# A change to a kernel

A Trainium2 kernel in Tile. Each change is traced through the code before it is run; then its result is given, and at the end why.

## The inputs

From the reference program:

~~~python
D_MODEL = 1024
BATCH = 1
SEQ = 512
DEPTH = 2
GRID_W = 64
CTX_LEN = 256
EPS = 1e-6
N_MOD = 6
HEAD_DIM = 64
N_Q_HEADS = D_MODEL // 128
N_KV_HEADS = N_Q_HEADS // 4
Q_GROUP = N_Q_HEADS // N_KV_HEADS
Q_W = N_Q_HEADS * HEAD_DIM
KV_W = N_KV_HEADS * HEAD_DIM
Q_BLOCK = 128
ROPE_THETA = 10000.0
ROPE_AXIS_DIM = HEAD_DIM // 2
ROPE_FREQS = ROPE_AXIS_DIM // 2
GMLP_CHUNK = 128
GMLP_GROUPS = 4
GMLP_WIDTH = D_MODEL // 2
GMLP_GROUP_W = GMLP_WIDTH // GMLP_GROUPS
GLA_HEADS = 4
GLA_QK_W = D_MODEL // 4
GLA_V_W = D_MODEL // 2
GLA_DK = GLA_QK_W // GLA_HEADS
GLA_DV = GLA_V_W // GLA_HEADS
GLA_RANK = 16
GLA_TAU = 16.0
GLA_CHUNK = 64
FFN_HIDDEN = 128 * ((8 * D_MODEL // 3 + 127) // 128)
CONV_WIDTH = 3
IN_SPLITS = (GMLP_WIDTH, GMLP_WIDTH, Q_W, KV_W, KV_W, GLA_QK_W, GLA_QK_W, GLA_V_W, GLA_RANK, GLA_RANK, GLA_V_W, D_MODEL, D_MODEL, D_MODEL)
IN_WIDTH = sum(IN_SPLITS)
kernel_name = "hybrid_gated_branch_diffusion_block"
~~~

The reference program's inputs, by name, type and shape:

~~~text
x: float32 [1, 512, 1024]
c: float32 [1, 1024]
ctx: float32 [1, 256, 1024]
c_ctx: float32 [1024]
w_ada: float32 [2, 1024, 6144]
b_ada: float32 [2, 6144]
norm1_g: float32 [2, 1024]
norm2_g: float32 [2, 1024]
w_in: float32 [2, 1024, 6432]
q_norm_g: float32 [2, 64]
k_norm_g: float32 [2, 64]
gmlp_norm_g: float32 [2, 512]
w_spatial: float32 [2, 4, 128, 128]
b_spatial: float32 [2, 4, 128]
w_alpha2: float32 [2, 2, 16, 256]
b_alpha: float32 [2, 2, 256]
gla_norm_g: float32 [2, 512]
w_br_a: float32 [2, 512, 1024]
w_br_b: float32 [2, 512, 1024]
w_br_c: float32 [2, 512, 1024]
w_out: float32 [2, 1024, 1024]
w_ffn_up: float32 [2, 1024, 5632]
conv_w: float32 [2, 3, 5632]
conv_b: float32 [2, 5632]
w_ffn_down: float32 [2, 2816, 1024]
final_norm_g: float32 [1024]
~~~

## The kernel

This version passes the check below.

~~~python
import math
from contextlib import ExitStack
import numpy as np
import concourse.bass as bass
import concourse.tile as tile
from concourse import mybir
from concourse._compat import with_exitstack
F32 = mybir.dt.float32
F32R = mybir.dt.float32r
I32 = mybir.dt.int32
AF = mybir.ActivationFunctionType
ALU = mybir.AluOpType
PSUM = bass.MemoryType.PSUM
P = 128
D = 1024
KT = 8
TX = 512
TC = 256
TA = TX + TC
EPS = 1e-6
HID = 2816
NH = HID // P
GELU_C = 0.7978845608028654
GELU_A = 0.044715
RS2 = 0.7071067811865476
SWAP = [(i + 16) % 32 for i in range(32)]
C_N1, C_N2, C_BADA, C_QG, C_QGP, C_KG, C_KGP, C_GMG, C_BAL, C_GLG, C_CW, C_CB = (
    0, 8, 16, 64, 65, 66, 67, 68, 72, 76, 80, 80 + 132)
C_LAYER = 80 + 132 + 44
C_FNG = 2 * C_LAYER
C_EPS = C_FNG + 8
C_EPS4 = C_EPS + 1
NCV = C_EPS + 2
FB_W = (416, 512, 256)
@with_exitstack
def hybrid_kernel(ctx: ExitStack, tc: tile.TileContext, A: dict, out: bass.AP):
    nc = tc.nc
    V, S, G, TE = nc.vector, nc.scalar, nc.gpsimd, nc.tensor
    cnt = [0]
    ph = ["init"]
    pace = [None, None]
    def opened(name, bufs=1, **kw):
        cm = tc.tile_pool(name=name, bufs=bufs, **kw)
        return cm, cm.__enter__()
    def close(cm):
        cm.__exit__(None, None, None)
    def T(pl, shape, tag, dt=F32, bufs=None):
        cnt[0] += 1
        return pl.tile(shape, dt, tag=tag, name=f"{ph[0]}__{tag}_{cnt[0]}", **({} if bufs is None else {"bufs": bufs}))
    cp = ctx.enter_context(tc.tile_pool(name="const", bufs=1))
    wp = ctx.enter_context(tc.tile_pool(name="w", bufs=1))
    tp = ctx.enter_context(tc.tile_pool(name="tmp", bufs=1))
    hp = ctx.enter_context(tc.tile_pool(name="h", bufs=1))
    def tmp(w=TA, dt=F32):
        return T(tp, [P, w], "t", dt, bufs=4)
    def ftmp(w=TA, dt=F32):
        return T(tp, [P, w], "f", dt, bufs=2)
    ident = T(cp, [P, P], "ident")
    G.dma_start(out=ident, in_=A["ident"])
    cv = T(cp, [P, NCV], "cv")
    G.dma_start(out=cv, in_=A["cvec"])
    ones = T(cp, [P, 3, P], "ones")
    G.dma_start(out=ones, in_=A["ones"])
    mods = [T(cp, [P, 48, 2], f"mods{l}") for l in range(2)]
    amod = T(cp, [P, 8, 2], "amod")
    def wload(src, n=D):
        raw = T(wp, [P, D], "wr", bufs=4)
        nc.sync.dma_start(out=raw[:, :n], in_=src)
        return raw
    def ada_load(pl, src, nb):
        w = T(pl, [P, D], "wa", bufs=nb)
        nc.sync.dma_start(out=w, in_=src)
        return w
    def ada_tile(pl, cond, l, j, nb=2):
        w = ada_load(pl, A["w_ada"][l, j], nb)
        for i in range(2):
            junk = T(pl, [P, D], "junk", dt=mybir.dt.bfloat16, bufs=1)
            V.scalar_tensor_tensor(junk, w, 1.0, cond[:, i, :], ALU.mult, ALU.mult, accum_out=mods[l][:, j, i:i + 1])
    def ada(pl, cond, l, chunks, nb=2):
        for ch in chunks:
            for kt in range(KT):
                old, ph[0] = ph[0], f"ada{l}"
                with tc.issue_after(pace[0].ins):
                    ada_tile(pl, cond, l, ch * 8 + kt, nb)
                    if kt == KT - 1:
                        ada_bias(l, ch)
                ph[0] = old
                yield
    def first_mod(psf, k):
        raw = ada_load(condp, A["w_ada0"][k], 6)
        ps = T(psf, [P, 512], "fb")
        for q in range(KT):
            TE.matmul(out=ps[0:2, 0:P], lhsT=condT[:, 0, q, :], rhs=raw[:, q * P:(q + 1) * P],
                      start=(q == 0), stop=(q == KT - 1))
        ada_tile(condp, cond, 0, 8 + k, 6)
        b = C_BADA
        m = mods[0]
        V.tensor_tensor(out=m[:, 8 + k, :], in0=m[:, 8 + k, :], in1=cv[:, b + 8 + k:b + 9 + k].to_broadcast([P, 2]), op=ALU.add)
        V.scalar_tensor_tensor(amod[:, k, :], m[:, 8 + k, :], 1.0, cv[:, C_N1 + k:C_N1 + k + 1].to_broadcast([P, 2]),
                               ALU.add, ALU.mult)
        shr = T(xin, [2, P], "shr", bufs=2)
        S.copy(out=shr, in_=ps[0:2, 0:P])
        yield
        TE.transpose(ps[:, 256:258], shr, ident[0:2, 0:2])
        V.tensor_tensor(out=m[:, k, :], in0=ps[:, 256:258], in1=cv[:, b + k:b + k + 1].to_broadcast([P, 2]), op=ALU.add)
        yield
    def ada_bias(l, ch):
        c0 = l * C_LAYER + C_BADA + ch * 8
        m = mods[l][:, ch * 8:ch * 8 + 8, :]
        V.tensor_tensor(out=m, in0=m, in1=cv[:, c0:c0 + 8].unsqueeze(2).to_broadcast([P, 8, 2]), op=ALU.add)
    def drain(gen, n=None):
        while n is None or n > 0:
            if next(gen, "end") == "end":
                return
            if n is not None:
                n -= 1
    def ranges(W):
        return [(0, 0, TX)] if W == TX else [(0, 0, TX), (1, TX, TA)]
    def colmm(ps, lhsT, rhs, W):
        for _, a, b in ranges(W):
            TE.matmul(out=ps[:, a:b], lhsT=lhsT, rhs=rhs[:, a:b], start=True, stop=True)
    def rstd_of(ps, n):
        y0 = tmp()
        S.activation(y0[:, :n], ps, AF.Abs_reciprocal_sqrt, bias=cv[:, C_EPS:C_EPS + 1])
        y2 = tmp()
        S.activation(y2[:, :n], y0[:, :n], AF.Square, scale=RS2)
        V.scalar_tensor_tensor(y2[:, :n], ps, EPS, y2[:, :n], ALU.add, ALU.mult)
        V.scalar_tensor_tensor(y0[:, :n], y2[:, :n], 1.5, y0[:, :n], ALU.subtract, ALU.mult, reverse0=True)
        return y0
    def acc_sq(ss, first, x):
        n = x.shape[-1]
        if first:
            S.activation(ss[:, :n], x, AF.Square)
        else:
            sq = tmp()
            S.activation(sq[:, :n], x, AF.Square)
            V.tensor_tensor(out=ss[:, :n], in0=ss[:, :n], in1=sq[:, :n], op=ALU.add)
    def norm_r(ss, n, psb, tag):
        ps = T(psb, [P, 512], tag)
        TE.matmul(out=ps[:, :n], lhsT=ones[:, 0, :], rhs=ss[:, :n], start=True, stop=True)
        return rstd_of(ps[:, :n], n)
    def htiles():
        return ([T(hp, [P, TA], "hh", F32R, bufs=8) for _ in range(KT)],
                [T(hp, [P, TA], "hl", F32R, bufs=8) for _ in range(KT)])
    def set_amod(l, gcol, scale_ch):
        c = l * C_LAYER + gcol
        V.scalar_tensor_tensor(amod, mods[l][:, scale_ch * 8:scale_ch * 8 + 8, :], 1.0,
                               cv[:, c:c + 8].unsqueeze(2).to_broadcast([P, 8, 2]), ALU.add, ALU.mult)
    def h_tile(l, x, k, rg, r, shift_ch, h):
        i, a, b = rg
        n = b - a
        t = tmp()
        sh = mods[l][:, shift_ch * 8 + k, i:i + 1]
        hi, lo = h[0][k][:, a:b], h[1][k][:, a:b]
        V.scalar_tensor_tensor(t[:, :n], x[:, a:b], amod[:, k, i:i + 1], r[:, :n], ALU.mult, ALU.mult)
        S.activation(hi, t[:, :n], AF.Identity, bias=sh)
        V.scalar_tensor_tensor(lo, t[:, :n], sh, hi.bitcast(F32), ALU.add, ALU.subtract)
    def split(hi, lo, src):
        S.copy(out=hi, in_=src)
        return V.tensor_tensor(out=lo, in0=src, in1=hi.bitcast(F32), op=ALU.subtract)
    def wsplit(raw, n):
        wh = T(wp, [P, 512], "wh", F32R, bufs=4)
        wl = T(wp, [P, 512], "wl", F32R, bufs=4)
        pace[1] = split(wh[:, :n], wl[:, :n], raw)
        return wh, wl
    def wsplits(raw, K):
        return [wsplit(raw[:, k0 * P:min(k0 + 4, K) * P], min(4, K - k0) * P) for k0 in range(0, K, 4)]
    def mm3(ps, w, k, K, hi, lo, rg):
        c = (k % 4) * P
        a_h, a_l = w[k // 4][0][:, c:c + P], w[k // 4][1][:, c:c + P]
        f, e = (k == 0), (k == K - 1)
        for _, a, b in rg:
            TE.matmul(out=ps[:, a:b], lhsT=a_h, rhs=hi[k][:, a:b], start=f, stop=False)
            TE.matmul(out=ps[:, a:b], lhsT=a_h, rhs=lo[k][:, a:b], start=False, stop=False)
        for _, a, b in rg:
            TE.matmul(out=ps[:, a:b], lhsT=a_l, rhs=hi[k][:, a:b], start=False, stop=e)
    def mtile_g(psb, raw, K, hi, lo, rg):
        ps = T(psb, [P, 1024], "big")
        if isinstance(rg, int):
            rg = ranges(rg)
        w = wsplits(raw, K)
        for k in range(K):
            mm3(ps, w, k, K, hi, lo, rg)
            if k % 2 == 1 and k < K - 1:
                yield
        return ps
    def mtile(*a):
        g = mtile_g(*a)
        while True:
            try:
                next(g)
            except StopIteration as e:
                return e.value
    def gelu2(dst, ps, t):
        S.activation(t, ps, AF.Square)
        V.scalar_tensor_tensor(t, t, 1.0 / GELU_A, ps, ALU.add, ALU.mult)
        S.activation(t, t, AF.Tanh, scale=GELU_C * GELU_A)
        V.scalar_tensor_tensor(dst, t, 1.0, ps, ALU.add, ALU.mult)
    spill, xsp = A["spill"], A["xsp"]
    ph[0] = "start"
    cond_cm, condp = opened("cond0")
    x_cm, xin = opened("xin")
    condT = T(xin, [P, 2, KT, 2], "condT")
    nc.sync.dma_start(out=condT[:, 0], in_=A["condT"])
    xres = []
    for k in range(KT):
        t = T(xin, [P, TA], "xin", bufs=8)
        nc.sync.dma_start(out=t, in_=A["xc"][:, k, :])
        xres.append(t)
    S.activation(condT[:, 1], condT[:, 0], AF.Tanh, scale=0.5)
    V.scalar_tensor_tensor(condT[:, 0], condT[:, 1], 1.0, condT[:, 0], ALU.add, ALU.mult)
    V.tensor_scalar(out=condT[:, 0], in0=condT[:, 0], scalar1=0.5, scalar2=None, op0=ALU.mult)
    h = htiles()
    psf_cm, psf = opened("psf0", bufs=8, space=PSUM)
    cond = T(condp, [P, 2, D], "cond")
    onef = T(xin, [P, P], "onef")
    G.memset(onef, 1.0)
    for i in range(2):
        for q0 in (0, 4):
            pc = T(psf, [P, 512], "fb")
            for q in range(q0, q0 + 4):
                dg = T(xin, [P, P], "dg", bufs=8)
                V.tensor_scalar(out=dg, in0=ident, scalar1=condT[:, 0, q, i:i + 1], scalar2=None, op0=ALU.mult)
                TE.matmul(out=pc[:, (q - q0) * P:(q - q0 + 1) * P], lhsT=onef, rhs=dg, start=True, stop=True)
            S.copy(out=cond[:, i, q0 * P:(q0 + 4) * P], in_=pc)
    nc.sync.dma_start(out=A["csp"], in_=cond[0:1])
    sss = [T(psf, [P, 512], "fb") for _ in range(2)]
    for k in range(KT):
        sq = tmp()
        S.activation(sq, xres[k], AF.Square)
        for i, a, b in ranges(TA):
            TE.matmul(out=sss[i][:, :b - a], lhsT=ones[:, 0, :], rhs=sq[:, a:b], start=(k == 0), stop=(k == KT - 1))
    rr = []
    for l in range(2):
        W = TA if l == 0 else TX
        ntx = 6 if l == 0 else 4
        lc = l * C_LAYER
        hh, hl = h
        ph[0] = f"L{l}fb"
        def h_next(k, rg):
            h_tile(l, xres[k], k, rg, rr[rg[0]], 0, h)
        vs_cm, vsp = opened("vst%d" % l, side="right")
        vst = [T(vsp, [P, 256], "vst", F32R, bufs=6) for _ in range(6)]
        qgs = T(vsp, [P, 2], "qgs")
        V.tensor_scalar(out=qgs, in0=cv[:, lc + C_QG:lc + C_QG + 2], scalar1=0.125, scalar2=None, op0=ALU.mult)
        gv_cm, gvp = opened("gv%d" % l, side="right")
        gv = [T(gvp, [P, 512], "gv", bufs=6) for _ in range(6)]
        atok = [T(gvp, [P, 32], "atok", bufs=6) for _ in range(6)]
        al_cm, alp = opened("al%d" % l, side="right")
        wsp = T(alp, [P, 4, P], "wsp")
        G.dma_start(out=wsp, in_=A["wsp"][l])
        bsp = T(alp, [P, 4, P], "bsp")
        G.dma_start(out=bsp, in_=A["bsp"][l])
        v2 = [T(alp, [P, 512], "v2", bufs=6) for _ in range(ntx)]
        ssv = T(alp, [P, 24], "ssv")
        def v_part(ps, tok):
            t = tmp()
            gelu2(v2[tok], ps, t[:, :512])
            for g in range(4):
                j = ftmp()
                S.activation(j[:, :P], v2[tok][:, g * P:(g + 1) * P], AF.Square,
                             accum_out=ssv[:, tok * 4 + g:tok * 4 + g + 1])
        if l == 1:
            psf_cm, psf = opened("psf1", bufs=8, space=PSUM)
        order = (0, 1, 2) if l == 0 else (1, 0, 2)
        for gi in order:
            n = FB_W[gi]
            toks = range(ntx if gi == 1 else 6)
            begin = gi == order[0]
            if begin and l == 0:
                ada0 = ada(condp, cond, 0, (2,), 6)
                rr = [rstd_of(sss[i][:, :b - a], b - a) for i, a, b in ranges(TA)]
                fm = [first_mod(psf, k) for k in range(KT)]
                next(fm[0])
                next(fm[1])
                next(fm[0])
            if gi == 2:
                for tk in toks:
                    a, b = tk * P, (tk + 1) * P
                    ps = T(psf, [P, 512], "fb")[:, :n]
                    for k in range(KT):
                        wh, wl = [w_[:, (k % 2) * n:(k % 2 + 1) * n] for w_ in w[k // 2]]
                        TE.matmul(out=ps, lhsT=hh[k][:, a:b], rhs=wh, start=(k == 0), stop=False)
                        TE.matmul(out=ps, lhsT=hh[k][:, a:b], rhs=wl, start=False, stop=False)
                        TE.matmul(out=ps, lhsT=hl[k][:, a:b], rhs=wh, start=False, stop=(k == 7))
                    if tk % 2:
                        S.copy(out=gv[tk][:, 256:512], in_=ps)
                    else:
                        V.tensor_copy(out=gv[tk][:, 256:512], in_=ps)
                continue
            pss = [T(psf, [P, 512], "fb")[:, :n] for _ in toks]
            for k in range(KT):
                if k % 2 == 0:
                    raw = wload(A["w_fb%d" % gi][l, :, k * n:(k + 2) * n], 2 * n)
                if begin and l == 0:
                    if k < 6:
                        next(fm[k + 2])
                    if k < 7:
                        next(fm[k + 1])
                    for rg in ranges(W):
                        h_next(k, rg)
                elif gi == 0 and l == 1:
                    h_next(k, (1, TX, TA))
                wh, wl = wsplit(raw[:, (k % 2) * n:(k % 2 + 1) * n], n)
                if begin and l == 1 and k == 4:
                    rr.append(norm_r(sss[1], TC, psf, "fb"))
                for tk in toks:
                    a, b = tk * P, (tk + 1) * P
                    TE.matmul(out=pss[tk], lhsT=hh[k][:, a:b], rhs=wh[:, :n], start=(k == 0), stop=False)
                    TE.matmul(out=pss[tk], lhsT=hh[k][:, a:b], rhs=wl[:, :n], start=False, stop=False)
                    TE.matmul(out=pss[tk], lhsT=hl[k][:, a:b], rhs=wh[:, :n], start=False, stop=(k == 7))
                pace[0] = pace[1]
                if l == 0 and gi == 1:
                    drain(ada0, 1)
                if l == 1 and k % 2 == 0:
                    drain(ada1, 1)
            if gi == 0:
                close(x_cm)
            if order.index(gi) == 1:
                w = []
                for k in range(0, KT, 4):
                    w += wsplits(wload(A["w_fb2"][l, :, k * FB_W[2]:(k + 4) * FB_W[2]]), KT)
            for tk in toks:
                ps = pss[tk]
                if gi == 0:
                    S.copy(out=atok[tk], in_=ps[:, 128:160])
                    v4 = vst[tk].rearrange("p (a b) -> p a b", b=64)
                    src = ps[:, 0:128].rearrange("p (a b) -> p a b", b=64)
                    split(v4[:, 0:4:3, :], v4[:, 1:3, :], src)
                    V.tensor_copy(out=gv[tk][:, 0:256], in_=ps[:, 160:416])
                else:
                    v_part(ps, tk)
        close(psf_cm)
        if l == 0:
            close(cond_cm)
        psb_cm, psb = opened("psb%d" % l, bufs=3, space=PSUM)
        psm_cm, psm = opened("psm%d" % l, bufs=2, space=PSUM)
        yp_cm, yp = opened("y%d" % l)
        def ytile():
            return T(yp, [P, W], "y", F32R, bufs=12), T(yp, [P, W], "y", F32R, bufs=12)
        ph[0] = f"L{l}gla"
        yc_h, yc_l = [], []
        gla_cm, gp = opened("gla%d" % l)
        a1T = T(gp, [32, TA], "a1T")
        w2 = T(gp, [32, 4, P], "w2")
        G.dma_start(out=w2, in_=A["w2"][l])
        amask = T(gp, [P, 2, P], "amask", I32)
        G.dma_start(out=amask, in_=A["amask"])
        smask = T(gp, [P, TA], "smask", mybir.dt.bfloat16)
        G.memset(smask, 1.0)
        G.memset(smask[:, ::64], 0.0)
        at = T(psb, [P, 1024], "big")
        for tk in range(6):
            TE.transpose(at[0:32, tk * P:(tk + 1) * P], atok[tk], ident)
        S.copy(out=a1T, in_=at[0:32, :TA])
        def gla_decay(pair):
            ep, em, dcs = [], [], []
            for hd in (2 * pair, 2 * pair + 1):
                pz = T(psb, [P, 1024], "big")
                colmm(pz, w2[:, hd, :], a1T, TA)
                ba = cv[:, lc + C_BAL + hd:lc + C_BAL + hd + 1]
                e_ = T(gp, [P, TA], "E+", bufs=3)
                z_ = T(gp, [P, TA], "E-", bufs=3)
                S.activation(e_, pz[:, :TA], AF.Abs, bias=ba)
                V.tensor_scalar(out=z_, in0=pz[:, :TA], scalar1=ba, scalar2=0.0, op0=ALU.add, op1=ALU.min)
                S.activation(e_, e_, AF.Exp, scale=-1.0)
                ep.append(e_)
                em.append(z_)
            for z_, e_ in zip(em, ep):
                S.activation(e_, e_, AF.Ln, bias=1.0)
            for z_, e_ in zip(em, ep):
                V.tensor_tensor(out=z_, in0=z_, in1=e_, op=ALU.subtract)
                V.tensor_tensor_scan(z_[0:64], smask[0:64], z_[0:64], 0.0, ALU.mult, ALU.add)
                V.tensor_tensor_scan(z_[64:128, ::-1], smask[64:128], z_[64:128, ::-1], 0.0, ALU.mult, ALU.add)
                S.activation(e_, z_, AF.Exp, scale=1.0 / 16)
                S.activation(z_, z_, AF.Exp, scale=-1.0 / 16)
                dec = T(gp, [P, 12], "dec", bufs=4)
                e3 = e_.rearrange("p (c j) -> p c j", j=64)
                V.tensor_copy(out=dec[0:64], in_=e3[0:64, :, 63])
                V.tensor_copy(out=dec[64:128], in_=e3[64:128, :, 0])
                dcs.append(dec)
            return ep, em, dcs
        first = gla_decay(0)
        ph[0] = f"L{l}gmlp"
        rv = T(alp, [P, 24], "rv")
        rw = T(alp, [P, 24], "rw")
        n4 = ntx * 4
        V.tensor_scalar(out=ssv[:, :n4], in0=ssv[:, :n4], scalar1=1.0 / P, scalar2=4 * EPS, op0=ALU.mult, op1=ALU.add)
        S.activation(rv[:, :n4], ssv[:, :n4], AF.Abs_reciprocal_sqrt)
        S.activation(rw[:, :n4], rv[:, :n4], AF.Square, scale=RS2)
        V.tensor_tensor(out=rw[:, :n4], in0=rw[:, :n4], in1=ssv[:, :n4], op=ALU.mult)
        V.scalar_tensor_tensor(rv[:, :n4], rw[:, :n4], 1.5, rv[:, :n4], ALU.subtract, ALU.mult, reverse0=True)
        for tk in range(ntx):
            V.tensor_tensor(out=v2[tk].rearrange("p (g c) -> p g c", c=P), in0=v2[tk].rearrange("p (g c) -> p g c", c=P),
                            in1=rv[:, tk * 4:tk * 4 + 4].unsqueeze(2).to_broadcast([P, 4, P]), op=ALU.mult)
        ya_h, ya_l = [], []
        def gmlp_u(g):
            pu = mtile(psb, wload(A["w_u"][l, g]), KT, hh, hl, W)
            u2 = tmp()
            t = tmp()
            gelu2(u2[:, :W], pu[:, :W], t[:, :W])
            return u2
        def gmlp_f(g, u2):
            pf = T(psb, [P, 1024], "big")
            for tk in range(ntx):
                TE.matmul(out=pf[:, tk * P:(tk + 1) * P], lhsT=v2[tk][:, g * P:(g + 1) * P], rhs=wsp[:, g, :],
                          start=True, stop=True)
            f = ftmp()
            V.scalar_tensor_tensor(f[:, :W].rearrange("p (n i) -> p n i", i=P), pf[:, :W].rearrange("p (n i) -> p n i", i=P),
                                   cv[:, lc + C_GMG + g:lc + C_GMG + g + 1],
                                   bsp[:, g, :].unsqueeze(1).to_broadcast([P, ntx, P]), ALU.mult, ALU.add)
            V.scalar_tensor_tensor(f[:, :W], f[:, :W], 0.5, u2[:, :W], ALU.mult, ALU.mult)
            hi, lo = ytile()
            split(hi, lo, f[:, :W])
            ya_h.append(hi)
            ya_l.append(lo)
        prev = None
        for g in range(4):
            u2 = gmlp_u(g)
            if prev is not None:
                gmlp_f(g - 1, prev)
            prev = u2
        gmlp_f(3, prev)
        close(al_cm)
        def merge(name, step, gate, yh, yl, mo=None, side=None):
            for m in range(8):
                if side is not None:
                    drain(*side)
                old, ph[0] = ph[0], f"L{l}{name}"
                pg = yield from mtile_g(psb, wload(A["w_g"][l, gate * 8 + m]), KT, hh, hl, W)
                ph[0] = f"L{l}{name}"
                th = ftmp()
                S.activation(th[:, :W], pg[:, :W], AF.Tanh, scale=0.5)
                ph[0] = old
                yield
                old, ph[0] = ph[0], f"L{l}{name}"
                if m % 2 == 0:
                    raw = wload(A["w_br"][l, gate * 4 + m // 2])
                py = mtile(psb, raw[:, (m % 2) * 512:(m % 2 + 1) * 512], 4, yh, yl, W)
                pace[0] = V.scalar_tensor_tensor(th[:, :W], th[:, :W], 1.0, py[:, :W], ALU.add, ALU.mult)
                if step > 0:
                    pv = T(mo[0], [P, W], "pv", bufs=1)
                    nc.sync.dma_start(out=pv[:, :W], in_=spill[m, :, :W])
                    V.tensor_tensor(out=th[:, :W], in0=th[:, :W], in1=pv[:, :W], op=ALU.add)
                if step < 2:
                    nc.sync.dma_start(out=spill[m, :, :W], in_=th[:, :W])
                else:
                    hi = T(mo[0], [P, W], "m", F32R, bufs=16)
                    lo = T(mo[0], [P, W], "m", F32R, bufs=16)
                    S.activation(hi, th[:, :W], AF.Identity, scale=0.5)
                    V.scalar_tensor_tensor(lo, th[:, :W], 0.5, hi.bitcast(F32), ALU.mult, ALU.subtract)
                    mo[1].append(hi)
                    mo[2].append(lo)
                ph[0] = old
                yield
        fill = merge("mga", 0, 0, ya_h, ya_l, None, None if l == 0 else (ada1, 1))
        ph[0] = f"L{l}gla"
        gb_cm, gb = opened("glb%d" % l, side="right")
        zb = []
        for i in range(2):
            z = T(gb, [P, 4, P], f"zb{i}")
            G.memset(z, 0.0)
            zb.append(z)
        def gla_pair(pair, dk):
            ep, em, dcs = dk
            pq = mtile(psb, wload(A["w_gq"][l, pair]), KT, hh, hl, W)
            qin, kin = ep, em
            for i in range(2):
                for d in range(2):
                    q_ = ep[i][d * 64:d * 64 + 64, :W]
                    V.scalar_tensor_tensor(q_, pq[i * 64:i * 64 + 64, :W], 0.125, q_, ALU.mult, ALU.mult)
            pk = mtile(psb, wload(A["w_gk"][l, pair]), KT, hh, hl, TA)
            kst = []
            for i in range(2):
                for d in range(2):
                    k_ = em[i][d * 64:d * 64 + 64]
                    V.tensor_tensor(out=k_, in0=pk[i * 64:i * 64 + 64, :TA], in1=k_, op=ALU.mult)
                ks = tmp()
                V.tensor_tensor(out=ks.rearrange("p (c j) -> p c j", j=64),
                                in0=kin[i].rearrange("p (c j) -> p c j", j=64),
                                in1=dcs[i].unsqueeze(2).to_broadcast([P, 12, 64]), op=ALU.mult)
                kst.append(ks)
            yield
            kt_, sl, am_ = [], [], [[], []]
            def attend(i):
                for t0, t1 in ((0, 4), (4, 6))[:len(ranges(W))]:
                    n_ = t1 - t0
                    for d in range(2):
                        pa = T(psm, [P, 512], "sm")
                        for tk in range(t0, t1):
                            a, b = tk * P, (tk + 1) * P
                            TE.matmul(out=pa[:, (tk - t0) * P:(tk - t0 + 1) * P],
                                      lhsT=kin[i][d * 64:d * 64 + 64, a:b], rhs=qin[i][d * 64:d * 64 + 64, a:b],
                                      start=True, stop=True)
                        V.copy_predicated(zb[d][:, :n_, :], amask[:, d, :].unsqueeze(1).to_broadcast([P, n_, P]),
                                          pa[:, :n_ * P].rearrange("p (t i) -> p t i", i=P))
                    am = T(gb, [P, n_, P], f"am{t0}", bufs=2)
                    V.tensor_tensor(out=am, in0=zb[0][:, :n_, :], in1=zb[1][:, :n_, :], op=ALU.add)
                    am_[i] += [am[:, j, :] for j in range(n_)]
            for i in range(2):
                pt = T(psb, [P, 1024], "big")
                for tk in range(6):
                    TE.transpose(pt[:, tk * P:(tk + 1) * P], kst[i][:, tk * P:(tk + 1) * P], ident)
                ktok = T(gb, [P, TA], "ktok", bufs=2)
                S.copy(out=ktok, in_=pt[:, :TA])
                kt_.append(ktok)
                sall = T(gb, [P, 12, P], "sall", bufs=2)
                G.memset(sall[0:64, 8, :], 0.0)
                G.memset(sall[64:128, 11, :], 0.0)
                sl.append(sall)
            attend(0)
            yield
            def useg(i, cs_):
                ho = (2 * pair + i) * P
                pu = []
                for par in range(2):
                    pb = T(psm, [P, 512], "sm")
                    for n_, c in enumerate(cs_[par::2]):
                        TE.matmul(out=pb[:, n_ * P:(n_ + 1) * P],
                                  lhsT=kt_[i][par * 64:par * 64 + 64, (c // 2) * P:(c // 2 + 1) * P],
                                  rhs=gv[c // 2][par * 64:par * 64 + 64, ho:ho + P], start=True, stop=True)
                    pu.append(pb)
                return pu
            def step(i, pu, c0, r0, c, cn):
                n_ = (c - c0) // 2
                V.scalar_tensor_tensor(sl[i][r0:r0 + 64, cn, :], sl[i][r0:r0 + 64, c, :], dcs[i][r0:r0 + 64, c:c + 1],
                                       pu[c % 2][r0:r0 + 64, n_ * P:(n_ + 1) * P], ALU.mult, ALU.add)
            def ctx_states(i):
                pu = useg(i, [8, 9, 10, 11])
                for c, cn, c_, cn_ in ((8, 9, 11, 10), (9, 10, 10, 9), (10, 11, 9, 8), (11, 0, 8, 7)):
                    step(i, pu, 8, 0, c, cn)
                    step(i, pu, 8, 64, c_, cn_)
            def x_states(i):
                pu = useg(i, list(range(8)))
                for j in range(7):
                    step(i, pu, 0, 0, j, j + 1)
                    step(i, pu, 0, 64, 7 - j, 6 - j)
            def outp(i):
                hd = 2 * pair + i
                ho = hd * P
                po = T(psb, [P, 1024], "big")
                for tk in range(ntx):
                    TE.matmul(out=po[:, tk * P:(tk + 1) * P], lhsT=gv[tk][:, ho:ho + P], rhs=am_[i][tk],
                              start=True, stop=False)
                    for cc in range(2):
                        c = 2 * tk + cc
                        TE.matmul(out=po[:, c * 64:c * 64 + 64], lhsT=sl[i][:, c, :],
                                  rhs=qin[i][:, c * 64:c * 64 + 64], start=False, stop=(cc == 1))
                sq = tmp()
                S.activation(sq[:, :W], po[:, :W], AF.Square)
                o_s = qin[i]
                V.tensor_scalar(out=o_s[:, :W], in0=po[:, :W], scalar1=cv[:, lc + C_GLG + hd:lc + C_GLG + hd + 1],
                                scalar2=None, op0=ALU.mult)
                return sq
            def onorm(i, sq):
                p2 = T(psb, [P, 1024], "big")
                colmm(p2, ones[:, 2, :], sq, W)
                r = rstd_of(p2[:, :W], W)
                V.tensor_tensor(out=qin[i][:, :W], in0=qin[i][:, :W], in1=r[:, :W], op=ALU.mult)
            def ogate(i):
                hd = 2 * pair + i
                pr = mtile(psb, wload(A["w_r"][l, hd]), KT, hh, hl, W)
                o_s, th = qin[i], kin[i]
                S.activation(th[:, :W], pr[:, :W], AF.Tanh, scale=0.5)
                V.scalar_tensor_tensor(th[:, :W], th[:, :W], 1.0, pr[:, :W], ALU.add, ALU.mult)
                V.scalar_tensor_tensor(o_s[:, :W], o_s[:, :W], 0.5, th[:, :W], ALU.mult, ALU.mult)
                hi, lo = ytile()
                split(hi, lo, o_s[:, :W])
                yc_h.append(hi)
                yc_l.append(lo)
            ctx_states(0)
            yield
            attend(1)
            x_states(0)
            yield
            ctx_states(1)
            yield
            sq0 = outp(0)
            x_states(1)
            yield
            onorm(0, sq0)
            sq1 = outp(1)
            ogate(0)
            onorm(1, sq1)
            ogate(1)
        for pair in range(2):
            dk = first if pair == 0 else gla_decay(1)
            if pair == 1:
                drain(fill, 4)
            for _ in gla_pair(pair, dk):
                drain(fill, 4)
        drain(fill)
        close(gla_cm)
        close(gb_cm)
        close(gv_cm)
        ph[0] = f"L{l}att"
        yb_h, yb_l = [], []
        att_cm, ap = opened("att%d" % l)
        pre_cm, pp = opened("attp%d" % l)
        cs = T(pp, [P, 2, TX], "cs")
        nc.sync.dma_start(out=cs, in_=A["cs"])
        def qk_rope(ps, W_, g, gp_):
            sq = tmp()
            S.activation(sq[:, :W_], ps[:, :W_], AF.Square)
            sh = tmp()
            V.stream_shuffle(sh[:, :TX], ps[:, :TX], SWAP)
            qn = T(pp, [P, TA], "qn", bufs=2)
            V.scalar_tensor_tensor(qn[:, :TX], ps[:, :TX], g, cs[:, 0, :], ALU.mult, ALU.mult)
            if W_ > TX:
                V.tensor_scalar(out=qn[:, TX:W_], in0=ps[:, TX:W_], scalar1=g, scalar2=None, op0=ALU.mult)
            V.scalar_tensor_tensor(sh[:, :TX], sh[:, :TX], gp_, cs[:, 1, :], ALU.mult, ALU.mult)
            V.tensor_tensor(out=qn[:, :TX], in0=qn[:, :TX], in1=sh[:, :TX], op=ALU.add)
            return qn, sq
        def qk_norm(qn, sq, W_):
            p2 = T(psb, [P, 1024], "big")
            colmm(p2, ones[:, 1, :], sq, W_)
            r = rstd_of(p2[:, :W_], W_)
            V.tensor_tensor(out=qn[:, :W_], in0=qn[:, :W_], in1=r[:, :W_], op=ALU.mult)
        khh = [T(ap, [P, TA], f"khh{i}", F32R) for i in range(2)]
        kl = T(ap, [P, TA], "kl", F32R)
        qst = {}
        def kstack(kn):
            for i in range(2):
                kk, r = khh[i], slice(i * 64, i * 64 + 64)
                for d in range(2):
                    S.copy(out=kk[d * 64:d * 64 + 64], in_=kn[r])
                V.tensor_tensor(out=kl[r], in0=kn[r], in1=kk[r].bitcast(F32), op=ALU.subtract)
        def qstack(t, qn):
            for i in range(2):
                qs = T(ap, [P, W], "qs", F32R, bufs=8)
                r0, r1 = i * 64, 64 - i * 64
                S.copy(out=qs[r0:r0 + 64], in_=qn[r0:r0 + 64, :W])
                V.tensor_tensor(out=qs[r1:r1 + 64], in0=qn[r0:r0 + 64, :W], in1=qs[r0:r0 + 64].bitcast(F32),
                                op=ALU.subtract)
                qst[t, i] = qs
        fill = merge("mgc", 1, 2, yc_h, yc_l, (ap,))
        pend = None
        for t in range(-1, 4):
            if t < 0:
                ps = mtile(psb, wload(A["w_k"][l]), KT, hh, hl, TA)
                now = qk_rope(ps, TA, cv[:, lc + C_KG:lc + C_KG + 1], cv[:, lc + C_KGP:lc + C_KGP + 1])
            else:
                ps = mtile(psb, wload(A["w_q"][l, t]), KT, hh, hl, W)
                now = qk_rope(ps, W, qgs[:, 0:1], qgs[:, 1:2])
            if pend is not None:
                qk_norm(pend[0], pend[1], TA if t == 0 else W)
                if t == 0:
                    kstack(pend[0])
                else:
                    qstack(t - 1, pend[0])
            pend = now
        drain(fill, 4)
        qk_norm(pend[0], pend[1], W)
        qstack(3, pend[0])
        close(pre_cm)
        drain(fill, 4)
        run_cm, rp = opened("attr%d" % l)
        units = [(t, i, qt) for t in range(4) for i in range(2) for qt in range(ntx)]
        ys, prs, pts = {}, {}, {}
        def keys(qt):
            return [(0, TX), (TX, TA)] if qt < 4 else [(TX, TA)]
        def scores(u):
            t, i, qt = u
            r0, q0 = i * 64, qt * P
            kr = keys(qt)
            c0 = kr[0][0]
            qs = qst[t, i]
            ps = T(psb, [P, 1024], "big")
            for a, b in kr:
                TE.matmul(out=ps[:, a:b], lhsT=qs[:, q0:q0 + P], rhs=khh[i][:, a:b], start=True, stop=False)
                TE.matmul(out=ps[:, a:b], lhsT=qs[r0:r0 + 64, q0:q0 + P], rhs=kl[r0:r0 + 64, a:b], start=False, stop=True)
            st = T(rp, [P, 4], "st", bufs=4)
            V.reduce_max(out=st[:, 0:1], in_=ps[:, c0:TA], axis=mybir.AxisListType.X, negate=True)
            pr = T(rp, [P, TA], "pr", bufs=2)
            S.activation(pr[:, c0:TA], ps[:, c0:TA], AF.Exp, bias=st[:, 0:1], accum_out=st[:, 1:2])
            V.reciprocal(out=st[:, 2:3], in_=st[:, 1:2])
            V.tensor_scalar(out=pr[:, c0:TA], in0=pr[:, c0:TA], scalar1=st[:, 2:3], scalar2=None, op0=ALU.mult)
            prs[u] = pr
        def turn(u):
            t, i, qt = u
            k0, qq = keys(qt)[0][0] // P, qt % 2
            if qq == 0:
                pts[t, i, qt // 2] = (T(rp, [P, 6, 256], "pt", F32R, bufs=4), T(rp, [P, 6, 256], "pt", F32R, bufs=4))
            pth, ptl = pts[t, i, qt // 2]
            pr = prs.pop(u)
            for ka in range(k0, 6, 3) if k0 == 0 else (k0,):
                kb = min(ka + 3, 6)
                pt = T(psm, [P, 512], "sm")
                for kt in range(ka, kb):
                    TE.transpose(pt[:, (kt - ka) * P:(kt - ka + 1) * P], pr[:, kt * P:(kt + 1) * P], ident)
                src = pt[:, :(kb - ka) * P].rearrange("p (k q) -> p k q", q=P)
                split(pth[:, ka:kb, qq * P:(qq + 1) * P], ptl[:, ka:kb, qq * P:(qq + 1) * P], src)
        def weigh(u):
            t, i, qt = u
            qh = qt // 2
            k0 = keys(qt)[0][0] // P
            r0, r1 = i * 64, 64 - i * 64
            pth, ptl = pts.pop((t, i, qh))
            pv = T(psm, [P, 512], "sm")
            for kt in range(k0, 6):
                vv = vst[kt][:, i * P:(i + 1) * P]
                TE.matmul(out=pv[:, :256], lhsT=vv, rhs=pth[:, kt, :], start=(kt == k0), stop=False)
                TE.matmul(out=pv[:, :256], lhsT=vv, rhs=ptl[:, kt, :], start=False, stop=(kt == 5))
            if t not in ys:
                ys[t] = T(rp, [P, W], "yraw", bufs=1)
            y = ys[t]
            yo = T(rp, [P, 256], "yo", bufs=1)
            S.copy(out=yo[r0:r0 + 64], in_=pv[r1:r1 + 64, :256])
            V.tensor_tensor(out=y[r0:r0 + 64, qh * 256:qh * 256 + 256], in0=pv[r0:r0 + 64, :256],
                            in1=yo[r0:r0 + 64], op=ALU.add)
            if i == 1 and qt == ntx - 1:
                hi, lo = ytile()
                split(hi, lo, y)
                yb_h.append(hi)
                yb_l.append(lo)
        nu = len(units)
        due = 0.0
        for s in range(nu + 4):
            if s < nu:
                scores(units[s])
            if 0 <= s - 2 < nu:
                turn(units[s - 2])
            if s < nu:
                due += 40 / nu
                while due >= 1.0:
                    drain(fill, 1)
                    due -= 1.0
            if 0 <= s - 4 < nu and units[s - 4][2] % 2 == 1:
                weigh(units[s - 4])
        drain(fill)
        close(run_cm)
        close(att_cm)
        close(vs_cm)
        if l == 0:
            cond_cm, condp = opened("cond1", side="right")
            cond = T(condp, [P, 2, D], "cond")
            nc.sync.dma_start(out=cond, in_=A["csp"][0].partition_broadcast(P))
            ada0 = ada(condp, cond, 0, (4, 3, 5))
            ada1 = ada(condp, cond, 1, (1, 0, 2, 4, 3, 5))
        ph[0] = f"L{l}mgb"
        mp_cm, mp = opened("m%d" % l, side="right")
        mh, ml = [], []
        for _ in merge("mgb", 2, 1, yb_h, yb_l, (mp, mh, ml), (ada0, 2) if l == 0 else (ada1, 1)):
            pass
        close(yp_cm)
        ph[0] = f"L{l}wo"
        x_cm, xpool = opened("x%d" % l)
        xm = [T(xpool, [P, W], "x", bufs=8) for _ in range(KT)]
        rgs = ranges(TA) if l == 0 else [(0, 0, 256), (0, 256, 512)]
        set_amod(l, C_N2, 4)
        h = htiles()
        def resid(m, ps, rg, gate_ch, x0):
            i, a, b = rg
            pace[0] = V.scalar_tensor_tensor(xm[m][:, a:b], ps[:, a:b], mods[l][:, gate_ch * 8 + m, i:i + 1], x0, ALU.mult, ALU.add)
        rr = []
        def two_parts(src, K, ah, al, done, ll, shift_ch):
            sss = [T(xpool, [P, TX], "ss", bufs=2) for _ in rgs]
            kept = {}
            for n_, rg in enumerate(rgs):
                for x_, m in enumerate(range(KT) if n_ == 0 else (7, 6, 0, 1, 2, 3, 4, 5)):
                    w = kept.pop(m, None) or wsplits(wload(src(m), K * P), K)
                    if n_ == 0 and m >= 6:
                        kept[m] = w
                    ps = T(psb, [P, 1024], "big")
                    for k in range(K):
                        mm3(ps, w, k, K, ah, al, [rg])
                    done(n_, rg, m, ps)
                    acc_sq(sss[n_], x_ == 0, xm[m][:, rg[1]:rg[2]])
                    if n_ == 1 and x_ == 1:
                        rr[:] = [norm_r(sss[0], rgs[0][2] - rgs[0][1], psm, "sm")]
                    if n_ == 1 and 2 <= x_ < 6:
                        for k in (2 * x_ - 4, 2 * x_ - 3):
                            if ll is None:
                                final(rgs[0], rr[0], k)
                            else:
                                h_tile(ll, xm[k], k, rgs[0], rr[0], shift_ch, h)
            return sss[1]
        def wo_done(n_, rg, m, ps):
            _, a, b = rg
            x0 = ftmp()
            nc.sync.dma_start(out=x0[:, a:b], in_=A["xc"][:, m, a:b] if l == 0 else xsp[m, :, a:b])
            resid(m, ps, rg, 2, x0[:, a:b])
        ss1 = two_parts(lambda m: A["w_o"][l, m], KT, mh, ml, wo_done, l, 3)
        close(mp_cm)
        ph[0] = f"L{l}ffn"
        ff_cm, fp = opened("ffn%d" % l, side="right")
        acts = {}
        def up_half(j, half, pu=None):
            jj = half * NH + j
            if pu is None:
                pu = mtile(psb, wload(A["w_up"][l, jj]), KT, h[0], h[1], W)
            ac = T(fp, [P, W], "ac", bufs=4)
            cwt = [cv[:, lc + C_CW + tap * 44 + jj:lc + C_CW + tap * 44 + jj + 1] for tap in range(3)]
            S.activation(ac, pu[:, :W], AF.Identity, bias=cv[:, lc + C_CB + jj:lc + C_CB + jj + 1], scale=cwt[1])
            for _, a, b in ranges(W):
                V.scalar_tensor_tensor(ac[:, a + 1:b], pu[:, a:b - 1], cwt[0], ac[:, a + 1:b], ALU.mult, ALU.add)
                pace[0] = V.scalar_tensor_tensor(ac[:, a:b - 1], pu[:, a + 1:b], cwt[2], ac[:, a:b - 1], ALU.mult, ALU.add)
            return ac
        def up(j):
            pus = [None, None]
            if j == 0:
                pus = [T(psb, [P, 1024], "big") for _ in range(2)]
                ws = [wsplits(wload(A["w_up"][l, half * NH]), KT) for half in range(2)]
                for n_, rg in enumerate(rgs):
                    for i in range(2):
                        for k in range(KT):
                            mm3(pus[i], ws[i], k, KT, h[0], h[1], [rg])
                        if n_ == 0 and i == 0:
                            rr.append(norm_r(ss1, rgs[1][2] - rgs[1][1], psm, "sm"))
                            for k in range(KT):
                                h_tile(l, xm[k], k, rgs[1], rr[1], 3, h)
            g_ = up_half(j, 0, pus[0])
            v_ = up_half(j, 1, pus[1])
            th = ftmp()
            S.activation(th[:, :W], g_, AF.Tanh, scale=0.5)
            V.scalar_tensor_tensor(th[:, :W], th[:, :W], 1.0, g_, ALU.add, ALU.mult)
            V.scalar_tensor_tensor(th[:, :W], th[:, :W], 0.5, v_, ALU.mult, ALU.mult)
            hi = T(fp, [P, W], "act", F32R, bufs=18)
            lo = T(fp, [P, W], "act", F32R, bufs=18)
            split(hi, lo, th[:, :W])
            acts[j] = (hi, lo)
            drain(ada0 if l == 0 else ada1, 1)
        groups = [(0, 8), (8, 16), (16, 22)]
        for gi, (g0, g1) in enumerate(groups):
            for j in range(g0, g1):
                if j not in acts:
                    up(j)
            if g1 < NH:
                up(g1)
            ah = [acts[j][0] for j in range(g0, g1)]
            al = [acts[j][1] for j in range(g0, g1)]
            last = g1 == NH
            if last and l == 0:
                h = htiles()
                set_amod(1, C_N1, 1)
            def final(rg, r, k):
                _, a, b = rg
                x_ = xm[k][:, a:b]
                V.scalar_tensor_tensor(x_, x_, cv[:, C_FNG + k:C_FNG + k + 1], r[:, :b - a], ALU.mult, ALU.mult)
                nc.sync.dma_start(out=out[:, k, a:b], in_=x_)
            def down_done(n_, rg, m, ps):
                resid(m, ps, rg, 5, xm[m][:, rg[1]:rg[2]])
                if l == 0 and n_ == 0:
                    nc.sync.dma_start(out=xsp[m], in_=xm[m][:, :TX])
            if last:
                ss1 = two_parts(lambda m: A["w_dn"][l, m, :, g0 * P:g1 * P], g1 - g0, ah, al, down_done,
                                1 if l == 0 else None, 0)
                continue
            for m in range(KT):
                raw = wload(A["w_dn"][l, m, :, g0 * P:g1 * P], (g1 - g0) * P)
                ps = mtile(psb, raw, g1 - g0, ah, al, W)
                for rg in ranges(W):
                    resid(m, ps, rg, 5, xm[m][:, rg[1]:rg[2]])
                if l == 0:
                    drain(ada1, 1)
        if l == 0:
            sss = [None, ss1]
            xres = xm
        else:
            rr.append(norm_r(ss1, 256, psm, "sm"))
            for k in range(KT):
                final(rgs[1], rr[1], k)
        close(ff_cm)
        if l == 1:
            close(cond_cm)
            close(x_cm)
        close(psm_cm)
        close(psb_cm)
def _mt(w):
    L, K, M = w.shape
    return np.ascontiguousarray(
        w.reshape(L, K // P, P, M // P, P).transpose(0, 3, 2, 1, 4).reshape(L, M // P, P, K))
def _pc(v):
    return v.reshape(-1, P).T
def _layout(I):
    I = {k: np.asarray(v) for k, v in I.items()}
    L = 2
    f32 = np.float32
    A = {}
    xc = np.concatenate([I["x"][0], I["ctx"][0]], axis=0)
    A["xc"] = np.ascontiguousarray(xc.T.reshape(KT, P, TA).transpose(1, 0, 2))
    wa = I["w_ada"]
    A["w_ada0"] = _mt(wa[:1, :, :D])[0]
    cT = np.stack([I["c"].reshape(D), I["c_ctx"].reshape(D)], axis=1)
    A["condT"] = np.ascontiguousarray(cT.reshape(KT, P, 2).transpose(1, 0, 2))
    A["w_ada"] = np.ascontiguousarray(wa.transpose(0, 2, 1).reshape(L, 48, P, D))
    w = I["w_in"]
    o = np.cumsum([0, 512, 512, 512, 128, 128, 256, 256, 512, 16, 16, 512, 1024, 1024, 1024])
    u, v, q, k, vv, gq, gk, gv, af, ab, r, ga, gb, gc = [w[:, :, o[i]:o[i + 1]] for i in range(14)]
    groups = [np.concatenate([vv, af, ab, gv[:, :, :256]], axis=2), v, gv[:, :, 256:]]
    for i, g in enumerate(groups):
        n = g.shape[2]
        A["w_fb%d" % i] = np.ascontiguousarray(g.reshape(L, KT, P, n).transpose(0, 2, 1, 3).reshape(L, P, KT * n))
    A["w_u"], A["w_k"], A["w_gq"], A["w_gk"], A["w_r"] = _mt(u), _mt(k)[:, 0], _mt(gq), _mt(gk), _mt(r)
    A["w_k"] = np.ascontiguousarray(A["w_k"])
    perm = np.concatenate([np.concatenate([np.arange(t * 64, t * 64 + 64), np.arange((t + 4) * 64, (t + 4) * 64 + 64)])
                           for t in range(4)])
    A["w_q"] = _mt(q[:, :, perm])
    A["w_g"] = np.concatenate([_mt(ga), _mt(gb), _mt(gc)], axis=1)
    br = []
    for name in ("w_br_a", "w_br_b", "w_br_c"):
        b = I[name]
        if name == "w_br_b":
            b = b[:, perm, :]
        t = _mt(b)
        br.append(t.reshape(L, 4, 2, P, 512).transpose(0, 1, 3, 2, 4).reshape(L, 4, P, 1024))
    A["w_br"] = np.ascontiguousarray(np.concatenate(br, axis=1))
    A["w_o"], A["w_up"], A["w_dn"] = _mt(I["w_out"]), _mt(I["w_ffn_up"]), _mt(I["w_ffn_down"])
    A["wsp"] = np.ascontiguousarray(I["w_spatial"].transpose(0, 3, 1, 2))
    A["bsp"] = np.ascontiguousarray(np.broadcast_to(I["b_spatial"][:, None], (L, P, 4, P)))
    w2 = np.zeros((L, 32, 4, P), f32)
    a2 = I["w_alpha2"].reshape(L, 2, 16, 4, 64)
    w2[:, 0:16, :, 0:64] = a2[:, 0]
    w2[:, 16:32, :, 64:128] = a2[:, 1]
    A["w2"] = w2
    cols = []
    sw = np.arange(64).reshape(2, 2, 16)[:, ::-1].reshape(64)
    for l in range(L):
        cols += [_pc(I["norm1_g"][l]), _pc(I["norm2_g"][l]), _pc(I["b_ada"][l])]
        for n in ("q_norm_g", "k_norm_g"):
            g = I[n][l]
            cols += [np.tile(g, 2)[:, None], np.tile(g[sw], 2)[:, None]]
        cols.append(_pc(I["gmlp_norm_g"][l]))
        ba = I["b_alpha"][l].reshape(2, 4, 64)
        cols.append(np.concatenate([ba[0].T, ba[1].T], axis=0))
        cols.append(_pc(I["gla_norm_g"][l]))
        for t in range(3):
            cols.append(_pc(I["conv_w"][l, t]))
        cols.append(_pc(I["conv_b"][l]))
    cols.append(_pc(I["final_norm_g"]))
    cols += [np.full((P, 1), EPS, f32), np.full((P, 1), 4 * EPS, f32)]
    A["cvec"] = np.ascontiguousarray(np.concatenate(cols, axis=1).astype(f32, copy=False))
    A["ident"] = np.eye(P, dtype=f32)
    bd = np.zeros((P, P), f32)
    bd[:64, :64] = 1.0 / 64
    bd[64:, 64:] = 1.0 / 64
    A["ones"] = np.ascontiguousarray(np.stack([np.full((P, P), 1.0 / D, f32), bd, np.full((P, P), 1.0 / P, f32)], axis=1))
    t = np.arange(TX)
    inv = (f32(10000.0) ** (-np.arange(16, dtype=f32) / f32(16))).astype(f32)
    d = np.arange(64)
    pos = np.where((d < 32)[:, None], (t // 64)[None], (t % 64)[None]).astype(f32)
    ang = (pos * inv[d % 16][:, None]).astype(f32)
    sgn = np.where(d % 32 < 16, f32(-1), f32(1))[:, None]
    A["cs"] = np.ascontiguousarray(np.stack([np.tile(np.cos(ang), (2, 1)), np.tile(np.sin(ang) * sgn, (2, 1))],
                                            axis=1).astype(f32))
    j = np.arange(P)[:, None]
    i = np.arange(P)[None]
    same = (j // 64) == (i // 64)
    A["amask"] = np.ascontiguousarray(np.stack([same & (j <= i), same & (j >= i)], axis=1).astype(np.int32))
    return A
def kernel(**inputs):
    import concourse.bacc as _bacc
    from concourse.bass_utils import run_bass_kernel_spmd as _run
    arrays = _layout(inputs)
    nc = _bacc.Bacc("TRN2", target_bir_lowering=False, num_devices=1, dynamic_dma_scratch_size=8192)
    A = {}
    for n, a in arrays.items():
        A[n] = nc.dram_tensor(n, a.shape, mybir.dt.from_np(a.dtype), kind="ExternalInput").ap()
    A["spill"] = nc.dram_tensor("spill", (KT, P, TA), F32, kind="Internal").ap()
    A["csp"] = nc.dram_tensor("csp", (1, 2, D), F32, kind="Internal").ap()
    A["xsp"] = nc.dram_tensor("xsp", (KT, P, TX), F32, kind="Internal").ap()
    o = nc.dram_tensor("outT", (P, KT, TX), F32, kind="ExternalOutput").ap()
    with tile.TileContext(nc) as tc:
        with tc.manual_schedule(engines={mybir.EngineType.PE}):
            hybrid_kernel(tc, A, o)
    r = _run(nc, [arrays], core_ids=[0])
    y = r.results[0]["outT"]
    return np.ascontiguousarray(y.transpose(2, 1, 0).reshape(1, TX, D))
~~~

## The check

Each version is built for the chip and then run in the instruction-level simulator with its race detector on. The run must end, and the outputs must be finite and agree with the reference within bounds. A version can fail by a data race, a semaphore race, a deadlock, NaN or inf, wrong values, a read of memory that it has not written, or a refusal by the build. The simulator fills memory that was never written with NaN and refuses most reads of bytes that still belong to an earlier tile. Tile gives a tile its slot at its first write; tiles of one tag take their slots in the order in which the code first writes them, while other ready work may be reordered; a deadlock over slots is found when the kernel is built. The race detector takes semaphore waits and drains, with what follows from them, as order. Queue order serves between TensorE's matmuls and transposes, except in the row-tile case below; on another engine it does not order a compute instruction's write after an earlier compute instruction's read, whatever the distance. It also counts as data races, when nothing orders them, two engines on one PSUM bank and 32-partition quadrant, reads included; two matmuls from different row tiles of one tiling mode into one bank and quadrant; and two Pool instructions in which different Q7 cores both read or both write the same 16 partitions, the cores being counted from each operand's start partition. A wait on an engine's compute instruction covers its earlier compute instructions. Most reads of SBUF or PSUM bytes last written under another tensor's name are refused, padding included.

## Change 1, to the kernel above

~~~diff
--- before.py
+++ after.py
@@ -588,7 +588,7 @@
             if pair == 1:
                 drain(fill, 4)
             for _ in gla_pair(pair, dk):
-                drain(fill, 4)
+                drain(fill, 3)
         drain(fill)
         close(gla_cm)
         close(gb_cm)
@@ -721,7 +721,7 @@
             if 0 <= s - 2 < nu:
                 turn(units[s - 2])
             if s < nu:
-                due += 40 / nu
+                due += 32 / nu
                 while due >= 1.0:
                     drain(fill, 1)
                     due -= 1.0
~~~

### Trace

1. Hunks in order.
 - Hunk 1: each yield of `gla_pair` now advances `fill` (merge "mga") by 3, not 4. It touches the trace order of `big`, `wh`/`wl`, `wr`, `f`, and the life of the `y` tiles in `ya`.
 - Hunk 2: in the attention loop `due += 32 / nu` replaces `40 / nu`, so `fill` (merge "mgc") advances more slowly. Same tags, with the life of the `yc` tiles, `yraw`, `yo` and `sm`.

2. Length of one merge. `mtile_g` with K=8 yields where `k % 2 == 1 and k < K - 1`: k=1,3,5, three times. One yield follows `th` and one follows the branch product. That is 5 per m, 40 in all. The 40th `next` runs `mtile(psb, raw[...], 4, yh, yl, W)` for m=7, the last reader of all eight `yh`/`yl` tiles.

3. Hunk 1 by hand. `gla_pair` yields 6 times: after `kst`, `attend(0)`, `ctx_states(0)`, `x_states(0)`, `ctx_states(1)`, `x_states(1)`. Old: 24 + 4 + 24, so 40 was reached at the third yield of pair 1. New: 18 + 4 + 18 = 40 exactly, at pair 1's sixth yield.

4. Does the `y` tag (`bufs=12`) hold? `ya` takes 8 and pair 0's two `ogate` calls take 4, which makes 12. Pair 1's `ogate(0)` needs a 13th, traced after the sixth yield. By then the 40th `next` has issued m=7's product, ahead of it in TensorE's order, so `ya` can be released. It fits with no step to spare.

5. Does an open `pg` starve `big` or `wh` in hunk 1? After 18 steps (18 mod 5 = 3) pair 0's tail runs with `pg` and two `wh` held. That leaves two `big` and two `wh`. Each `mtile` there takes one `big` and two `wh`; `p2`, `po` and `pz` are read out by operations depending only on earlier matmuls. Slots come from a free pool, so the held ones are simply passed over. Nothing stalls.

6. Hunk 2, layer 0: `ntx`=6, `nu`=48. Before the loop `drain(fill, 4)` runs twice, giving 8 steps. Each trip adds 2/3. First trips: s=0 none, s=1 one step. Last scoring trip, s=47: 32 in all, total 40. Before the change the rate was 5/6.

7. When does attention need a recycled `y` slot? `ya` is gone and `yc` holds 8. `weigh` calls `ytile()` when `i == 1 and qt == ntx - 1`, two tiles per t. t=0 and t=1 bring the total to 12. t=2 is unit 35, weighed at s=39, and needs the 13th, so it needs a `yc` tile released.
 - Old count at s=39: floor(40·5/6)=33, plus 8, so `fill` was past 40.
 - New count: floor(40·2/3)=26, plus 8 = 34. The merge stands at m=6, and m=7's product is not yet traced.

8. Is that fatal, given that `split(hi, lo, y)` is on ScalarE and VectorE, which may run other ready work while it waits? TensorE is under `manual_schedule`, so it keeps code order; the question is whether it can reach the 40th step.
 - `ys[t] = T(rp, [P, W], "yraw", bufs=1)`: t=2's `yraw` stays held until its split has run.
 - s=41 weighs unit 37 (t=3, qt=1). `S.copy(out=yo...)` gets the sole `yo` slot, but the `V.tensor_tensor` into the new `yraw` cannot get one. `yo` and this `pv`, one of two `sm` slots, stay held.
 - s=42: `turn` uses the other `sm` slot and frees it; qt=2, so no weigh.
 - s=43: `turn` again, then weigh of unit 39 puts its `pv` in the second `sm` slot. Its `S.copy` to `yo` waits for `yo` (`bufs=1`). Both `sm` slots are now held.
 - s=44: `scores(units[44])`, then `turn(units[42])` must transpose into a new `sm` tile. TensorE stops there.

9. Fill count at that stop: floor(44·2/3)=29 through s=43, plus 8 = 37. Within s=44 the drain comes after `turn`. So step 40 lies behind the blocked transpose. The cycle is: transpose needs `sm`, held by `pv`; `pv` needs `yo` and `yraw`; `yraw` needs t=2's split; the split needs a `y` slot; `yc` needs m=7's product; that product follows the transpose on TensorE.

10. Layer 1, briefly: `nu`=32, rate 1, t=2 ends at unit 23, weighed at s=27 with 28+8=36 steps. It is short of 40 there as well, though layer 0 comes first.

11. Weighing: hunk 1 lands exactly on its limit and holds. Hunk 2 leaves the 13th `y` tile waiting on a product that TensorE's fixed order places after a transpose that cannot start. No reordering on ScalarE or VectorE frees a slot. The forecast is a slot deadlock found at the build.

Verdict before the run: it deadlocks (chance of passing: 4 in 100).

### Result

The version deadlocked.

~~~text
DeadlockException: Deadlock detected!
Tile L0att__y_984_5505 (needed by I-5507, InstTensorCopy from kernel.py::159) is waiting for a slot of tag 'y' of pool 'y0' (bufs=12); all of that tag's slots are held by L0gla__y_558_3273, L0gla__y_559_3274, L0gla__y_569_3349, L0gla__y_570_3350, L0mga__y_438_2348, L0mga__y_439_2349, L0mga__y_449_2424, L0mga__y_450_2425, L0mgc__y_783_4530, L0mgc__y_784_4531, L0mgc__y_889_5035, L0mgc__y_890_5036.
Tile L0att__yraw_1004_5602 (needed by I-5605, InstTensorTensor from kernel.py::709) is waiting for a slot of tag 'yraw' of pool 'attr0' (bufs=1); all of that tag's slots are held by L0mgc__yraw_904_5108.
Tile L0mgb__wh_1083_5994 (needed by I-5996, InstTensorCopy from kernel.py::159) is waiting for a slot of tag 'wh' of pool 'w' (bufs=4); all of that tag's slots are held by L0mgb__wh_1076_5933, L0mgb__wh_1078_5937, L0mgc__wh_1016_5631, L0mgc__wh_1064_5874.
Tile L0mgc__yo_1023_5688 (needed by I-5689, InstTensorCopy from kernel.py::708) is waiting for a slot of tag 'yo' of pool 'attr0' (bufs=1); all of that tag's slots are held by L0att__yo_1005_5603.
Tile L0mgc__sm_1029_5704 (needed by I-5705, InstMatmult from kernel.py::690) is waiting for a slot of tag 'sm' of pool 'psm0' (bufs=2); all of that tag's slots are held by L0att__sm_1003_5589, L0mgc__sm_1022_5675.
Tile L0mgb__wr_1133_6265 (needed by I-6266, InstDMACopy from kernel.py::68) is waiting for a slot of tag 'wr' of pool 'w' (bufs=4); all of that tag's slots are held by L0mgb__wr_1081_5991, L0mgb__wr_1094_6042, L0mgb__wr_1113_6152, L0mgb__wr_1120_6213.
Tile L0mgc__pr_1026_5698 (needed by I-5699, InstActivation from kernel.py::675) is waiting for a slot of tag 'pr' of pool 'attr0' (bufs=2); all of that tag's slots are held by L0att__pr_1008_5613, L0mgc__pr_1020_5654.
If the tiles on a line above must be live at the same time, raise bufs= for their tag or give some of them another tag.
  line 963, in kernel: with tile.TileContext(nc) as tc:
~~~

## Trying a fix

Steps 7 to 9 found this fault: L0att__y_984 lacks a y slot, four of twelve being L0mgc tiles; L0att__yraw_1004, yo_1023 and sm_1029 wait behind it. Step 40 must precede s=39's weigh. Fourteen steps before the loop supply that while keeping 32 / nu.

~~~diff
--- before.py
+++ after.py
@@ -654,5 +654,5 @@
         qstack(3, pend[0])
         close(pre_cm)
-        drain(fill, 4)
+        drain(fill, 10)
         run_cm, rp = opened("attr%d" % l)
         units = [(t, i, qt) for t in range(4) for i in range(2) for qt in range(ntx)]
~~~

Layer 0 then has 14 + 26 = 40 steps traced when s=39 weighs unit 35, so m=7's product precedes the 13th y tile and frees yc. Layer 1 has 14 + 28 = 42 by s=27, past 40. No tile or buffer is added. The new risk is a different step phase against big, wh and f, but only one merge step is open at a time. Layer 0 has no spare step, yet the order holds. Chance of passing: 90 in 100.

The patched version passed the check.

The run confirms the fault is cured with both hunks in; hunk 1 was not tested alone, and the patched version was not run on a chip. The patch moves six more merge steps ahead of the attention loop.

"Step 40 must precede s=39's weigh" is too strict: s=44's transpose is the bound, so "no spare step" is false; three remain. In the message the eight `yc` tiles are the four L0gla and the four L0mga ones; the four L0mgc tiles are t=0's and t=1's outputs.

## Why change 1 failed

The rule comes from the code and the message: a slot's last reader must not stand, in the fixed engine's order, behind an instruction that waits for that slot, directly or through other tiles. A split waiting on ScalarE and VectorE does not by itself stop TensorE.

Before the change, `due += 40 / nu` protected these lines: 33+8 steps stood at s=39, so the last product was already traced.

On a chip. The build stops while the instructions are being ordered, so no program exists and nothing reaches a chip.

The trace in hindsight. The forecast was right, and steps 7 to 9 decided it.

One count is loose. Step 6's "32 in all, total 40" ignores rounding: in floating point, three additions of 32/48 less the one step taken leave `due` just below 1, so every third trip's step comes a trip late and the loop makes 31 steps. `yraw_1004` still bears the `L0att` name, and `wh_1016` is numbered after it, so only 35 steps were done at s=41 where the floor gives 36. The counts at s=39 (34) and s=43 (37) hold, as does the patched version's 26 loop steps by s=39.

Step 5 overcounts as well. At the `k`=5 yield the first `wh`, which serves k=0 to 3, has already had its last reader, so one `wh` is held and three are left; its conclusion, that nothing stalls, is not harmed.

Step 10's shortfall in layer 1 is not in itself a deadlock. There the loop adds a step each trip, so step 40 is traced at s=31, before unit 27's weigh could take the second `sm` slot.

Step 4's "no step to spare" and step 11's "exactly on its limit" are too strict. Pair 1's `ogate` splits would wait on ScalarE and VectorE and hold nothing that TensorE needs, so the `drain(fill)` after the loop could still trace a late step 40. The patched version's pass shows only that `drain(fill, 3)` is enough.

To carry over. When a change delays a step that frees slots, find the first instruction on the fixed-order engine that would wait for those slots, directly or through other full tags, and count whether that step is traced before it.
